# A change to a kernel

A Trainium2 kernel in raw Bass. Each change is traced through the code before it is run; then its result is given, and at the end why.

## The inputs

From the reference program:

~~~python
D_MODEL = 1024
BATCH = 1
SEQ = 256
DEPTH = 1
N_META = 16
EPS = 1e-5
SSD_HEAD_DIM = 64
SSD_WIDTH = D_MODEL
SSD_HEADS = SSD_WIDTH // SSD_HEAD_DIM
SSD_GROUPS = 2
SSD_STATE = 128
SSD_CONV = 4
SSD_CHUNK = 128
GLA_HEADS = 4
GLA_K_WIDTH = D_MODEL // 2
GLA_V_WIDTH = D_MODEL
GLA_KEY_DIM = GLA_K_WIDTH // GLA_HEADS
GLA_VAL_DIM = GLA_V_WIDTH // GLA_HEADS
GLA_RANK = 16
GLA_TAU = 16.0
GLA_CHUNK = 16
MIX_WIDTH = SSD_WIDTH + GLA_V_WIDTH
XBC_WIDTH = SSD_WIDTH + 2 * SSD_GROUPS * SSD_STATE
IN_WIDTH = SSD_WIDTH + XBC_WIDTH + SSD_HEADS + 2 * GLA_K_WIDTH + 2 * GLA_V_WIDTH + GLA_RANK
N_EXPERTS = 32
TOP_K = 4
D_FF = D_MODEL
SWIGLU_LIMIT = 7.0
SWIGLU_ALPHA = 1.702
MOE_BLOCK = 256
kernel_name = "hymba_ssd_gla_moe_block"
_drawn_inputs = setup_inputs
def setup_inputs(seed: int = 0) -> dict:
    key = jax.random.key(seed)
    ks = jax.random.split(key, 24)
    f32 = jnp.float32
    nrm = lambda k, shape, scale: jax.random.normal(k, shape, f32) * scale
    dt = jnp.exp(jax.random.uniform(ks[6], (DEPTH, SSD_HEADS), f32)
                 * (math.log(0.1) - math.log(1e-3)) + math.log(1e-3))
    return {
        'x': nrm(ks[0], (BATCH, SEQ, D_MODEL), 1.0),
        'meta_tokens': nrm(ks[1], (N_META, D_MODEL), 1.0),
        'mix_norm_w': 1.0 + nrm(ks[2], (DEPTH, D_MODEL), 0.02),
        'w_in': nrm(ks[3], (DEPTH, D_MODEL, IN_WIDTH), D_MODEL ** -0.5),
        'conv_w': nrm(ks[4], (DEPTH, SSD_CONV, XBC_WIDTH), SSD_CONV ** -0.5),
        'conv_b': nrm(ks[5], (DEPTH, XBC_WIDTH), 0.01),
        'dt_bias': dt + jnp.log(-jnp.expm1(-dt)),
        'a_log': jnp.log(jax.random.uniform(ks[7], (DEPTH, SSD_HEADS), f32, 1.0, 16.0)),
        'd_skip': 1.0 + nrm(ks[8], (DEPTH, SSD_HEADS), 0.1),
        'ssd_norm_w': 1.0 + nrm(ks[9], (DEPTH, SSD_WIDTH), 0.02),
        'w_decay_up': nrm(ks[10], (DEPTH, GLA_RANK, GLA_K_WIDTH), GLA_RANK ** -0.5),
        'b_decay': nrm(ks[11], (DEPTH, GLA_K_WIDTH), 0.01),
        'gla_norm_w': 1.0 + nrm(ks[12], (DEPTH, GLA_VAL_DIM), 0.02),
        'w_out': nrm(ks[13], (DEPTH, MIX_WIDTH, D_MODEL), MIX_WIDTH ** -0.5),
        'ffn_norm_w': 1.0 + nrm(ks[14], (DEPTH, D_MODEL), 0.02),
        'w_router': nrm(ks[15], (DEPTH, D_MODEL, N_EXPERTS), D_MODEL ** -0.5),
        'b_router': nrm(ks[16], (DEPTH, N_EXPERTS), 0.01),
        'w_gate_up': nrm(ks[17], (DEPTH, N_EXPERTS, D_MODEL, 2 * D_FF), D_MODEL ** -0.5),
        'b_gate_up': nrm(ks[18], (DEPTH, N_EXPERTS, 2 * D_FF), 0.01),
        'w_down': nrm(ks[19], (DEPTH, N_EXPERTS, D_FF, D_MODEL), D_FF ** -0.5),
        'b_down': nrm(ks[20], (DEPTH, N_EXPERTS, D_MODEL), 0.01),
        'final_norm_w': 1.0 + nrm(ks[21], (D_MODEL,), 0.02),
    }
def setup_inputs(seed=0):
    import zlib
    import numpy as np
    out = dict(_drawn_inputs(seed))
    spreads = {}
    factors = {'conv_b': 2.823,
     'b_decay': 5.173,
     'gla_norm_w': 2.747,
     'b_gate_up': 8.0,
     'b_down': 8.0,
     'final_norm_w': 7.57,
     'b_router': 2.935}
    for name, (base, spread) in spreads.items():
        noise = np.random.default_rng([zlib.crc32(name.encode()), seed]).standard_normal(out[name].shape)
        drawn = base * np.exp(spread * noise) if base else spread * noise
        out[name] = jnp.asarray(drawn.astype(out[name].dtype))
    for name, factor in factors.items():
        out[name] = (out[name] * factor).astype(out[name].dtype)
    return out
~~~

## The kernel

This version passes the check below. Parts that the changes do not touch are left out, as marked.

~~~python
from contextlib import ExitStack
import concourse.bass as bass
from concourse import mybir
F32 = mybir.dt.float32
F32R = mybir.dt.float32r
BF16 = mybir.dt.bfloat16
I32 = mybir.dt.int32
U32 = mybir.dt.uint32
ALU = mybir.AluOpType
ACT = mybir.ActivationFunctionType
AX_X = mybir.AxisListType.X
P = 128
D = 1024
KC = D // P
META = 16
SEQ = 256
T = META + SEQ
EPS = 1e-5
# ... lines 19 to 28 left out
GH = 4
CH = 16
NCH = T // CH
TAU = 16.0
NE = 32
TOPK = 4
LIMIT = 7.0
ALPHA = 1.702
# ... lines 37 to 43 stand in the diff
PACK = 416
PANELS = [XBC0 + D, XBC0, XBC0 + 512, Q0, K0, V0, V0 + 512, 0, 512, G0, G0 + 512]
NP = len(PANELS)
MIX_FILLS = NP + 4
FIRST = 8
NPJ = FIRST + 4 * NP
OWNER = "R" * 6 + "V" + "A" + "V" * 12 + "V" * 8 + "A" * 8 + "A" * 16
# ... lines 51 to 57 stand in the diff
def hybrid_moe_kernel(nc, x, meta, mix_w, w_in, conv_w, conv_b, dt_bias, a_log, d_skip, ssd_w, w_up,
                      b_decay, gla_w, w_out, ffn_w, w_router, b_router, w_gu, b_gu, w_dn, b_dn, fin_w, out):
    with ExitStack() as ctx:
        def sb(name, shape, dt=F32):
            return ctx.enter_context(nc.sbuf_tensor(name, shape, dt))
        def sem(name):
            return ctx.enter_context(nc.semaphore(name))
        def next_address():
            return -(-nc.sbuf_base // 32) * 32
        def over(name, shape, dt, address):
# ... lines 68 to 76 stand in the diff
        slot_no = sb("slot_no", [P, 2, SLOTS])
        par = sb("par", [P, P])
        small = sb("small", [P, 64])
        acsT = sb("acsT", [HEADS, 384])
# ... lines 81 to 90 stand in the diff
        wsm_parts = over("wsm_parts", [P, 2, 368], F32R, c_at)
        reg_v = sb("reg_v", [P, KC * T + P])
        reg_r = sb("reg_r", [P, 3 * D])
        reg_q = sb("reg_q", [P, GH * SEQ])
        reg_a = sb("reg_a", [P, 2 * GH * T])
        reg_s = sb("reg_s", [P, 6 * PACK])
        reg_m = sb("reg_m", [P, 16 * SEQ])
        tmp = sb("tmp", [P, 2, SEQ])
        sq = sb("sq", [P, 2, SEQ])
        par_rows = reg_v[:, 0:P]
        u_raw = reg_a[:, :].rearrange("p (k n) -> p k n", k=KC)
        wsm = reg_s[:, 4 * T:4 * T + 368]
        junk = reg_r[:, 0:D]
        headrow = reg_r[0:HEADS, D:3 * D].rearrange("p (h n) -> p h n", h=HEADS)
        resets = reg_s[:, 0:GH * T]
        dta = reg_m[0:HEADS, 0:4 * T].rearrange("p (a n) -> p a n", a=4)
        wup = reg_m[0:RANK, 4 * T:4 * T + 512]
# ... lines 108 to 114 stand in the diff
        kx = reg_x[:, :].rearrange("p (b h n) -> p b h n", b=2, h=GH)
        mh = uh[:, :, 0:SEQ]
        ml = ul[:, :, 0:SEQ]
        xbc = reg_c[:, 0:12 * T].rearrange("p (c n) -> p c n", c=12)
        vT = reg_v[:, 0:KC * T].rearrange("p (c n) -> p c n", c=KC)
# ... lines 120 to 128 left out
        mixed = reg_m[:, :].rearrange("p (c n) -> p c n", c=16)
# ... lines 130 to 146 left out
        before = tmp[:, 1, 0:P]
# ... lines 148 to 165 left out
        bk = [ctx.enter_context(nc.psum_tensor(f"bank{i}", [P, 512], F32)) for i in range(8)]
# ... lines 167 to 176 left out
        filled = [sem(f"filled{i}") for i in range(RING)]
        used = sem("used")
        consts = sem("consts")
# ... lines 180 to 191 left out
        wh_a = sem("wh_a")
        wl_v = sem("wl_v")
        wl_g = sem("wl_g")
        half_t = sem("half_t")
        mh_a = sem("mh_a")
        ml_g = sem("ml_g")
        wo_t = sem("wo_t")
        par_t = sem("par_t")
        pj_full = sem("pj_full")
        pj_v = sem("pj_v")
        pj_a = sem("pj_a")
# ... lines 203 to 214 left out
        xs_v = sem("xs_v")
# ... lines 216 to 226 left out
        sc_v = sem("sc_v")
        o_t = sem("o_t")
        o_a = sem("o_a")
# ... lines 230 to 235 stand in the diff
        h_v = sem("h_v")
        xn_v = sem("xn_v")
        xt_t = sem("xt_t")
# ... lines 239 to 267 left out
        def panel_halves(n):
            m = n - FIRST
            slot = ring[:, (m // 4) % MRING, :]
            if n < NPJ:
                w = slot.rearrange("p (k c) -> p k c", k=KC)[:, :, (m % 4) * P:(m % 4 + 1) * P]
                return w[:, 0:4, :], w[:, 4:8, :]
            w = slot[:, (m % 4) * D:(m % 4 + 1) * D]
            return w[:, 0:512].rearrange("p (k c) -> p k c", k=4), w[:, 512:D].rearrange("p (k c) -> p k c", k=4)
# ... lines 276 to 282 stand in the diff
        def sweeps(eng, one_sweep, most_ready):
            one_sweep(0)
            eng.wait_ge(table_v, most_ready)
            count = eng.value_load(most[0:1, 0:1])
# ... lines 287 to 293 stand in the diff
        def _(sp):
            sp.dma_start(x_rows, x[0].rearrange("(t p) n -> p t n", p=P)).then_inc(x_in, 16)
            sp.dma_start(meta_rows, meta).then_inc(x_in, 16)
            sp.wait_ge(cleared, 1)
            small_cols = wsm[:, 0:KC * 32].rearrange("p (k n) -> p k n", k=KC)
            sp.dma_start(small_cols[:, :, 0:HEADS],
# ... lines 300 to 302 left out
            sp.wait_ge(par_in, 6 * 16)
            sp.wait_ge(small_in, 4 * 16)
            for f in range(MIX_FILLS):
                if f >= MRING:
                    sp.wait_ge(pj_full, FIRST + 4 * (f - MRING + 1))
                if f < NP:
                    c = PANELS[f]
                    sp.dma_start(ring[:, f % MRING, :].rearrange("p (k n) -> p k n", k=KC),
                                 w_in[0, :, c:c + 512].rearrange("(k p) n -> p k n", p=P)).then_inc(filled[f % MRING], 16)
                else:
                    r = (f - NP) * 512
                    sp.dma_start(ring[:, f % MRING, :].rearrange("p (k n) -> p k n", k=4),
                                 w_out[0, r:r + 512, :].rearrange("(k p) n -> p k n", p=P)).then_inc(filled[f % MRING], 16)
# ... lines 316 to 324 stand in the diff
                            dst = slot.rearrange("p (k n) -> p k n", k=2)
# ... lines 326 to 332 stand in the diff
            sp.wait_ge(stored, 16)
        @block.gpsimd
        def _(pool):
            g = nc.gpsimd
            g.memset(ident[:, :], 0.0).then_inc(consts, 1)
            g.memset(ones[:, :], 1.0).then_inc(consts, 1)
            g.memset(par_rows[:, :], 0.0).then_inc(consts, 1)
            pool.wait_ge(consts, 3)
# ... lines 341 to 348 stand in the diff
                                pattern=[[1, TILES[t][1]]], channel_multiplier=-1).then_inc(consts, 1)
            g.affine_select(out=resets.rearrange("p (c n) -> p c n", n=CH), in_=resets.rearrange("p (c n) -> p c n", n=CH),
                            compare_op=ALU.is_gt, fill=0.0, base=0, pattern=[[0, GH * NCH], [1, CH]],
                            channel_multiplier=0).then_inc(consts, 1)
            g.iota(slot_no[:, :, :], [[0, 2], [1, SLOTS]], base=0, channel_multiplier=0,
                   allow_small_or_imprecise_dtypes=True).then_inc(consts, 1)
# ... lines 355 to 375 stand in the diff
                    if c >= 2:
                        pool.wait_ge(ss_t, c - 1)
                    g.tensor_tensor(sq[:, c % 2, :], mixed[:, c, :], mixed[:, c, :], ALU.mult).then_inc(sq_g, 1)
                if n == ZZ + 1:
                    pool.wait_ge(y_v, 8)
                    g.dma_start(ffnw, ffn_w.broadcast_to([P, D])).then_inc(ffnw_in, 16)
# ... lines 382 to 389 left out
                if GG + 1 <= n < GG + 5:
                    for c in (2 * (n - GG - 1), 2 * (n - GG - 1) + 1):
                        pool.wait_ge(o_a, c + 1)
                        pool.wait_ge(ss_t, c + 7)
                        g.tensor_tensor(sq[:, c % 2, :], mixed[:, 8 + c, :], mixed[:, 8 + c, :], ALU.mult).then_inc(sq_g, 1)
                if n == NPJ:
                    pool.wait_ge(z_v, 16)
                    g.dma_start(wr, w_router[0].rearrange("(k p) n -> p k n", p=P)).then_inc(router_in, 16)
                    g.dma_start(br, b_router.broadcast_to([P, NE])).then_inc(router_in, 16)
# ... lines 399 to 403 left out
                if k >= 0:
                    pool.wait_ge(mh_a, k + 1)
                    if k >= 8:
                        pool.wait_ge(wo_t, k - 7)
                    g.tensor_tensor(ml[:, k % 8, :], mixed[:, k, :], mh[:, k % 8, :].bitcast(F32), ALU.subtract).then_inc(ml_g, 1)
            pool.wait_ge(wo_t, 16)
            g.dma_start(finw, fin_w.unsqueeze(0).broadcast_to([P, D])).then_inc(finw_in, 16)
        @block.tensor
        def _(pe):
            mm = nc.tensor.matmul
            tr = nc.tensor.transpose
            pe.wait_ge(consts, 4)
            pe.wait_ge(par_in, 6 * 16)
            tr(bk[7][:, 0:P], par_rows[:, :], ident[:, :]).then_inc(par_t, 1)
            for n in range(6):
# ... lines 419 to 422 left out
                for j in range(4):
                    c = (4 * (n % 2) + j) * P
                    if t == 0:
                        last = tr(bk[n % 2][:, j * P:j * P + META], meta_rows[:, c:c + P], ident[0:META, 0:META])
                    else:
                        last = tr(bk[n % 2][:, j * P:(j + 1) * P], x_rows[:, t - 1, c:c + P], ident[:, :])
                last.then_inc(pj_full, 1)
# ... lines 430 to 441 stand in the diff
            for n in (6, 7):
                bank_free(n)
                for k in range(KC):
                    c = slice(32 * k + 16 * (n - 6), 32 * k + 16 * (n - 6) + P)
                    last = split_mm(bk[n % 2][:, 0:T], (wsm_parts[:, 0, c], wsm_parts[:, 1, c]), (uh[:, k, :], ul[:, k, :]),
                                    k == 0, k == KC - 1)
                last.then_inc(pj_full, 1)
# ... lines 449 to 453 left out
            def decay_up():
                pe.wait_ge(pj_a, 1)
                pe.wait_ge(small_in, 64)
                for h in range(GH):
                    if h >= 2:
                        pe.wait_ge(dec_v, h - 1)
                    mm(bk[2 + h % 2][:, 0:T], wup[:, h * P:(h + 1) * P], alr, start=True, stop=True).then_inc(dec_t, 1)
# ... lines 461 to 475 left out
            def xs_rows(g):
# ... lines 477 to 480 left out
                if g >= 2:
                    pe.wait_ge(xs_v, g - 1)
# ... lines 483 to 486 left out
            def head_step(s):
                if s < HEADS:
                    if s >= 2:
                        pe.wait_ge(seg_v, 3 * (s - 1))
                    else:
                        pe.wait_ge(dec_v, GH)
                        pe.wait_ge(cols_v, 4)
                    mm(bk[2 + s % 2][:, 0:SEQ], headrow[:, s, :], acsT[:, META:T], start=True, stop=True).then_inc(bc_t, 1)
                if s >= 2:
# ... lines 496 to 499 left out
                    if h == 0:
                        pe.wait_ge(xs_v, 6)
# ... lines 502 to 507 left out
            def v_to_rows(g):
                t, half = g // 2, g % 2
                if g == 0:
                    pe.wait_ge(pj_a, freed(VV + 7, "A"))
# ... lines 512 to 518 left out
            def gla_scores(j):
                pe.wait_ge(kx_v, j)
                if j == 1:
                    pe.wait_ge(y_v, 8)
                for h in range(GH):
                    q = qd[:, h, (j - 1) * CH:j * CH]
                    for t in range(3):
                        c0, n, q0 = TILES[t]
                        if (j - 1) * CH >= q0:
                            c = c0 + (j - 1) * CH - q0
                            last = mm(bk[SCB[h]][:, c:c + CH], kx[:, j % 2, h, t * P:(t + 1) * P], q, start=True, stop=True)
                last.then_inc(kx_t, 1)
            def gla_out(i):
                h = i // 2
                pe.wait_ge(sc_v, GH)
                if i == 0:
                    pe.wait_ge(vt_a, 6)
                if i >= 2:
                    pe.wait_ge(o_a, i - 1)
                for t in range(3):
                    cols, q = tile_queries(t)
                    last = mm(bk[2 + i % 2][:, q], v_rows[:, t, i * P:(i + 1) * P], sc[:, h, cols],
                              start=(t == 0), stop=(t == 2), skip_group_check=True)
# ... lines 542 to 555 stand in the diff
                t0 = 0 if n < QQ or KK <= n < ZZ else META
                for half, low in ((0, wl_v), (1, wl_g)):
# ... lines 558 to 565 stand in the diff
                if n == 14:
                    key_columns()
                if n == 18:
                    c_times_b()
                if n in (20, 21):
                    for g in range(3 * (n - 20), 3 * (n - 19)):
                        xs_rows(g)
                for s in HEAD_STEPS.get(n, ()):
# ... lines 574 to 581 stand in the diff
                    gla_out(i)
                if n in (GG, GG + 1):
                    sum_squares(6 + n - GG)
# ... lines 585 to 593 stand in the diff
                    cols = slice(half * 512, (half + 1) * 512)
                    for t in range(2):
# ... lines 596 to 603 stand in the diff
                t, half = i // 2, i % 2
                pe.wait_ge(xn_v, t + 1)
                for j in range(4):
                    c = (4 * half + j) * P
                    last = tr(bk[i][:, j * P:(j + 1) * P], xn[:, t, c:c + P], ident[:, :])
# ... lines 609 to 624 left out
            tr(bk[3][0:NE, P:2 * P], gates[:, 1, 0:NE], ident[:, :]).then_inc(rank_t, 1)
# ... lines 626 to 642 left out
            def sweep(p):
                if isinstance(p, int):
                    pe.wait_ge(part_a, 3)
                gather(p * (NE + 1) + 1)
# ... lines 647 to 654 stand in the diff
                            for up in range(2):
                                for half in range(2):
                                    last = mm(bk[up][half * SLOTS:(half + 1) * SLOTS, :], xg[:, k, :],
                                              w[:, kk, up * D + half * 512:up * D + (half + 1) * 512],
                                              start=(k == 0), stop=False, skip_group_check=True)
                        last.then_inc(used, 1)
# ... lines 661 to 674 left out
                    for j in range(4):
                        last = tr(bk[3][:, j * P:(j + 1) * P], actS[:, j * P:(j + 1) * P], ident[:, :])
                    last.then_inc(at_t, 1)
# ... lines 678 to 685 stand in the diff
                                last = mm(bk[2][half * SLOTS:(half + 1) * SLOTS, :], actT[:, j, i - 4, :],
                                          w[:, j, half * 512:(half + 1) * 512],
                                          start=(i == 4 and j == 0), stop=(i == 5 and j == 3), skip_group_check=True)
                        last.then_inc(used if i == 4 else yd_t, 1)
                    pe.wait_ge(ys_a, e + (p * NE + 1))
                    for t in range(2):
                        for half in range(2):
# ... lines 693 to 695 left out
                            if t == half == 0:
                                last.then_inc(used, 1)
# ... lines 698 to 700 left out
        def _(act):
            a = nc.scalar
            def copy(out, in_):
                return a.activation(out, in_, ACT.Copy)
            act.wait_ge(consts, 3)
            r = 0
            for src, n in ((mix_w.rearrange("a (c p) -> (a c) p", p=P), 8),
# ... lines 708 to 712 left out
                act.dma_start(par_rows[r:r + n, :], src).then_inc(par_in, 16)
# ... lines 714 to 725 left out
            a.activation(ssx[:, 3:6], ssx[:, 3:6], ACT.Sqrt).then_inc(ssx_a, 1)
            act.wait_ge(small_in, 64)
            a.activation(small[0:HEADS, 2:3], small[0:HEADS, 1:2], ACT.Exp).then_inc(sp_a, 1)
            for n in range(6):
# ... lines 730 to 732 left out
                copy(uh[:, 4 * (n % 2):4 * (n % 2) + 4, c:c + w], u_raw[:, 4 * (n % 2):4 * (n % 2) + 4, c:c + w]).then_inc(high_a, 1)
                if n == 1:
                    act.wait_ge(wsm_in, 32)
                    copy(wsm_parts[:, 0, :], wsm).then_inc(wsm_a, 1)
            def high_halves(n):
                m = n - FIRST
# ... lines 739 to 752 stand in the diff
            copy(alr, bk[1][0:RANK, 0:T]).then_inc(pj_a, 1)
            high_halves(FIRST + 2)
            act.wait_ge(sp_v, 1)
# ... lines 756 to 758 left out
            for n in range(FIRST + 3, FIRST + 7):
                high_halves(n)
            act.wait_ge(dec_v, 5)
# ... lines 762 to 783 stand in the diff
                for s in HEAD_STEPS.get(n, ()):
                    if s < HEADS:
                        act.wait_ge(seg_v, 3 * (s + 1))
                        a.activation(seg[:, s % 2, :], seg[:, s % 2, :], ACT.Exp).then_inc(exp_a, 1)
                if n >= ZZ:
                    act.wait_ge(pj_full, n + 1)
                    if n >= ZZ + 2:
                        act.wait_ge(z_v, n - ZZ - 1)
                    a.activation(tmp[:, n % 2, :], bk[n % 2][:, 0:SEQ], ACT.Silu).then_inc(pj_a, 1)
                if ZZ <= n < ZZ + 6:
                    g = n - ZZ
                    act.wait_ge(vt_t, g + 1)
                    copy(v_rows[:, g // 2, (g % 2) * 512:(g % 2 + 1) * 512], bk[5][:, :]).then_inc(vt_a, 1)
                for i in OT_STEPS.get(n, ()):
# ... lines 798 to 812 stand in the diff
                a.activation(spare, x_rows[:, t, :], ACT.Square, accum_out=ssx[:, t:t + 1]).then_inc(ssx_a, 1)
                act.wait_ge(ssx_a, 5 + t)
            act.wait_ge(ssx_v, 2)
            a.activation(ssx[:, 2:4], ssx[:, 2:4], ACT.Sqrt).then_inc(ssx_a, 1)
# ... lines 817 to 820 left out
            copy(parts[:, 0, :, :], xn).then_inc(part_a, 1)
            act.wait_ge(part_v, 1)
            copy(parts[:, 1, :, :], xn).then_inc(part_a, 1)
            act.wait_ge(part_v, 2)
            copy(parts[:, 2, :, :], xn).then_inc(part_a, 1)
# ... lines 826 to 828 left out
            def sweep(p):
                act.wait_ge(gath_t, p * (NE + 1) + 1)
                copy(xg, bk[3][:, :].rearrange("p (k s) -> p k s", k=KC)).then_inc(xg_a, 1)
                with act.Fori(0, NE) as e:
# ... lines 833 to 835 left out
                    copy(gT, bk[2][:, 0:2 * P]).then_inc(gt_a, 1)
                    act.wait_ge(gath_t, e + (p * (NE + 1) + 2))
                    copy(xg, bk[3][:, :].rearrange("p (k s) -> p k s", k=KC)).then_inc(xg_a, 1)
                    act.wait_ge(yd_t, e + (p * NE + 1))
                    copy(yS, bk[2][:, :]).then_inc(ys_a, 1)
# ... lines 841 to 846 left out
            a.activation(ssx[:, 2:4], ssx[:, 2:4], ACT.Sqrt).then_inc(fin_a, 1)
        @block.vector
        def _(dve):
            v = nc.vector
            links = [0]
            def link(ins):
                links[0] += 1
                ins.then_inc(v_link, 1)
                dve.wait_ge(v_link, links[0])
# ... lines 856 to 864 left out
            v.tensor_scalar(ssx[:, 3:6], ssx[:, 0:3], 1.0 / D, EPS, ALU.mult, ALU.add).then_inc(ssx_v, 1)
            dve.wait_ge(ssx_a, 4)
            link(v.reciprocal(ssx[:, 3:6], ssx[:, 3:6]))
            v.tensor_scalar(meta_rows, meta_rows, ssx[0:META, 3:4], None, ALU.mult).then_inc(x_norm, 1)
            for t in range(2):
                v.tensor_scalar(x_rows[:, t, :], x_rows[:, t, :], ssx[:, 4 + t:5 + t], None, ALU.mult).then_inc(x_norm, 1)
# ... lines 871 to 876 stand in the diff
                dve.wait_ge(high_a, n + 1)
# ... lines 878 to 887 stand in the diff
                w = META if t == 0 else P
                c = 0 if t == 0 else META + (t - 1) * P
                dve.wait_ge(pj_full, n + 1)
                v.tensor_tensor(u_raw[:, k0:k0 + 4, c:c + w], bk[n % 2][:, :].rearrange("p (k n) -> p k n", k=4)[:, :, 0:w],
                                par[:, k0:k0 + 4].unsqueeze(2).broadcast_to([P, 4, w]), ALU.mult).then_inc(raw_v, 1)
                if n >= 1:
                    low_u(n - 1)
                if n == 2:
                    dve.wait_ge(wsm_a, 1)
                    v.tensor_tensor(wsm_parts[:, 1, :], wsm, wsm_parts[:, 0, :].bitcast(F32), ALU.subtract).then_inc(wsm_v, 1)
# ... lines 898 to 900 left out
            dve.wait_ge(pj_full, 7)
            dve.wait_ge(small_in, 64)
            v.tensor_scalar(dta[:, 0, :], bk[0][0:HEADS, 0:T], small[0:HEADS, 0:1], None, ALU.add).then_inc(pj_v, 1)
            dve.wait_ge(pj_v, 1)
            v.scalar_tensor_tensor(dta[:, 1, :], dta[:, 0, :], -1.0, dta[:, 0, :], ALU.mult, ALU.max).then_inc(sp_v, 1)
            dve.wait_ge(par_t, 2)
            link(v.tensor_copy(par[:, 82:90], bk[7][:, P:P + 8]))
            def conv(n):
# ... lines 909 to 911 left out
                dve.wait_ge(pj_full, n + 1)
# ... lines 913 to 917 left out
                v.scalar_tensor_tensor(o[:, 3:], bank[:, 0:T - 3], par[:, 8 + c:9 + c], o[:, 3:],
                                       ALU.mult, ALU.add).then_inc(pj_v, 1)
                dve.wait_ge(pj_v, freed(n, "V"))
# ... lines 921 to 931 left out
            v.scalar_tensor_tensor(dtT[:, 0:T], dta[:, 0, :], 0.0, dta[:, 3, :], ALU.max, ALU.add).then_inc(cols_v, 1)
# ... lines 933 to 936 left out
            v.tensor_tensor_scan(acsT[:, 0:T], dta[:, 1, :], dta[:, 0, :], 0.0, ALU.mult, ALU.add).then_inc(cols_v, 1)
            conv(12)
            for h in range(GH):
                dve.wait_ge(dec_t, h + 1)
                v.tensor_scalar(ga[:, h * T:(h + 1) * T], bk[2 + h % 2][:, 0:T], par[:, 76 + h:77 + h], None, ALU.add).then_inc(dec_v, 1)
            dve.wait_ge(dec_v, 4)
            v.scalar_tensor_tensor(gb, ga, -1.0, ga, ALU.mult, ALU.max).then_inc(dec_v, 1)
            conv(13)
            dve.wait_ge(dec_a, 2)
            dve.wait_ge(consts, ALL_CONSTS)
            v.scalar_tensor_tensor(gc, ga, 0.0, gb, ALU.min, ALU.subtract).then_inc(dec_v, 1)
            dve.wait_ge(dec_v, 6)
            v.tensor_tensor_scan(ga, resets, gc, 0.0, ALU.mult, ALU.add).then_inc(dec_v, 1)
# ... lines 950 to 958 left out
            v.tensor_tensor(g_chunks, ends.unsqueeze(2).broadcast_to([P, GH * NCH, CH]), g_chunks, ALU.subtract).then_inc(dec_v, 1)
            for n in (16, 17, 18):
                conv(n)
            for g in range(2):
# ... lines 963 to 968 stand in the diff
                v.tensor_tensor(dtx[:, t, half * 512:(half + 1) * 512].rearrange("p (h n) -> p h n", h=8),
                                bk[4 + g % 2][:, :].rearrange("p (h n) -> p h n", h=8),
                                keycols[:, 3 + t, 8 * half:8 * half + 8].unsqueeze(2).broadcast_to([P, 8, HD]),
                                ALU.mult).then_inc(xs_v, 1)
            def head_step(s):
                if s < HEADS:
# ... lines 975 to 979 left out
                    for t in range(3):
                        cols, q = tile_queries(t)
                        v.scalar_tensor_tensor(seg[:, s % 2, cols], bk[2 + s % 2][:, q], keycols[:, t, s:s + 1],
                                               minmask[:, cols], ALU.subtract, ALU.min).then_inc(seg_v, 1)
                if 1 <= s <= HEADS:
# ... lines 985 to 988 left out
                    v.tensor_tensor(hm[:, h % 2, :], seg[:, h % 2, :], cb[:, h // 8, :], ALU.mult).then_inc(m_v, 1)
                if s >= 2 and s % 2:
                    c = (s - 3) // 2
                    dve.wait_ge(y_t, 2 * c + 2)
                    v.scalar_tensor_tensor(mixed[:, c, :], xbc[:, c, META:], par[:, 82 + c:83 + c],
                                           bk[6 + c % 2][:, 0:SEQ], ALU.mult, ALU.add).then_inc(y_v, 1)
            def decayed_keys(j):
# ... lines 996 to 998 left out
                if j >= 2:
                    dve.wait_ge(kx_v, j - 1)
                    n = CH * (j - 1)
                    v.tensor_tensor(kx[:, b, :, 0:n], kx[:, 1 - b, :, 0:n],
                                    dec[:, :, j - 1:j].broadcast_to([P, GH, n]), ALU.mult)
# ... lines 1004 to 1010 stand in the diff
                    dve.wait_ge(dec_a, 6)
                    v.scalar_tensor_tensor(qd[:, h, :], bk[n % 2][:, 0:SEQ], float(P) ** -0.5, gb[:, h * T + META:(h + 1) * T],
                                           ALU.mult, ALU.mult).then_inc(pj_v, 1)
                if KK <= n < VV:
                    h = n - KK
                    dve.wait_ge(pj_full, n + 1)
                    v.tensor_tensor(gc[:, h * T:(h + 1) * T], bk[n % 2][:, 0:T], gc[:, h * T:(h + 1) * T], ALU.mult)
                    v.tensor_tensor(ga[:, h * T:(h + 1) * T], bk[n % 2][:, 0:T], ga[:, h * T:(h + 1) * T], ALU.mult).then_inc(pj_v, 1)
# ... lines 1019 to 1021 left out
                for s in HEAD_STEPS.get(n, ()):
                    head_step(s)
# ... lines 1024 to 1042 stand in the diff
                    dve.wait_ge(sq_g, 9 + c)
                    v.scalar_tensor_tensor(mixed[:, 8 + c, :], mixed[:, 8 + c, :], par[:, 80 + c % 2:81 + c % 2],
# ... lines 1045 to 1066 stand in the diff
            dve.wait_ge(wo_t, 16)
            dve.wait_ge(x_again, 16)
            for t in range(2):
# ... lines 1070 to 1073 left out
            v.tensor_scalar(ssx[:, 2:4], ssx[:, 0:2], 1.0 / D, EPS, ALU.mult, ALU.add).then_inc(ssx_v, 1)
# ... lines 1075 to 1077 left out
            for t in range(2):
                v.scalar_tensor_tensor(xn[:, t, :], x_rows[:, t, :], ssx[:, 2 + t:3 + t], ffnw, ALU.mult, ALU.mult).then_inc(xn_v, 1)
            dve.wait_ge(xt_t, 4)
            dve.wait_ge(xn_v, 2)
            for i in range(2):
                dve.wait_ge(part_a, i + 1)
                v.tensor_tensor(xn, xn, parts[:, i, :, :], ALU.subtract).then_inc(part_v, 1)
# ... lines 1085 to 1091 left out
            v.tensor_scalar(ssx[:, 4:6], m8[:, :, 0], -1.0, None, ALU.mult).then_inc(top_v, 1)
# ... lines 1093 to 1122 left out
            v.tensor_copy(gatesT[:, :], bk[3][0:NE, 0:SEQ]).then_inc(table_v, 1)
# ... lines 1124 to 1127 left out
            def sweep(p):
# ... lines 1129 to 1135 left out
                with dve.Fori(0, NE) as e:
                    dve.wait_ge(gu_t, e + (p * NE + 1))
                    v.tensor_copy(esel, ident[:, bass.ds(e, 1)].broadcast_to([P, SLOTS])).then_inc(esel_v, 1)
# ... lines 1139 to 1149 left out
                    v.scalar_tensor_tensor(upS, upS, 1.0, gateS, ALU.add, ALU.mult).then_inc(clip_v, 1)
                    dve.wait_ge(clip_v, e * 3 + (p * NE * 3 + 3))
                    dve.wait_ge(sig_a, e + (p * NE + 1))
                    v.tensor_tensor(actS, upS, sigS, ALU.mult).then_inc(act_v, 1)
# ... lines 1154 to 1163 left out
            v.tensor_scalar(ssx[:, 2:4], ssx[:, 0:2], 1.0 / D, EPS, ALU.mult, ALU.add).then_inc(fin_v, 1)
# ... lines 1165 to 1167 left out
            for t in range(2):
                v.scalar_tensor_tensor(xn[:, t, :], x_rows[:, t, :], ssx[:, 2 + t:3 + t], finw, ALU.mult, ALU.mult).then_inc(fin_v, 1)
# ... lines 1170 to 1191 left out
~~~

## The check

Each version is built for the chip and then run in the instruction-level simulator with its race detector on. The run must end, and the outputs must be finite and agree with the reference within bounds. A version can fail by a data race, a semaphore race, a deadlock, NaN or inf, wrong values, a read of memory that it has not written, or a refusal by the build. The simulator fills memory that was never written with NaN and refuses most reads of bytes that still belong to an earlier tile.

## Change 1, to the kernel above

~~~diff
--- before.py
+++ after.py
@@ -37,7 +37,8 @@
 SLOTS = 64
 SWEEPS = SEQ // SLOTS
 RING = 6
-MRING = RING - 1
+MRING = RING - 2
+SPLITS = 3
 SLOT = 4096
 CAUSAL = 1e30
 TILES = [(0, 256, 0), (256, 144, 112), (400, 16, 240)]
@@ -51,7 +52,8 @@
 B_C, XS, QQ, KK, VV, ZZ, GG = 8, 12, 20, 24, 28, 36, 44
 HEAD_STEPS = {n: [n - 21] for n in range(21, 33)}
 HEAD_STEPS.update({33: [12, 13], 34: [14, 15], 35: [16, 17]})
-GLA_STEPS = {36 + i: range(1 + 4 * i, 5 + 4 * i) for i in range(4)}
+GLA_STEPS = {37 + i: range(1 + 4 * i, 5 + 4 * i) for i in range(4)}
+RSTD_AT = ((2, 0), (2, 1), (3, 0), (3, 1), (0, 0), (0, 1))
 OT_STEPS = {41: [0, 1], 42: [2, 3, 4], 43: [5, 6, 7]}
 def freed(n, owner):
     return OWNER[:n + 1].count(owner)
@@ -68,9 +70,10 @@
             return nc.alloc_sbuf_tensor_at(name, shape, dt, offset=address)
         ring = sb("ring", [P, MRING, SLOT])
         split_at = next_address()
-        wh = sb("wh", [P, 2, D], F32R)
-        wl = sb("wl", [P, 2, D], F32R)
-        last_slot = over("last_slot", [P, SLOT], F32, split_at)
+        wh = sb("wh", [P, SPLITS, D], F32R)
+        wl = sb("wl", [P, SPLITS, D], F32R)
+        ul = sb("ul", [P, KC, T], F32R)
+        last_slots = over("last_slots", [P, 2, SLOT], F32, split_at)
         ident = sb("ident", [P, P])
         ones = sb("ones", [P, P])
         minmask = sb("minmask", [P, PACK])
@@ -81,10 +84,12 @@
         keycols = sb("keycols", [P, 6, HEADS])
         dec = sb("dec", [P, GH, NCH])
         ssx = sb("ssx", [P, 8])
+        one_col = sb("one_col", [P, 2 * GH - 1])
+        one_row = sb("one_row", [GH, GH, P])
+        rstd = sb("rstd", [GH, 2, SEQ])
         reg_x = sb("reg_x", [P, 3 * D])
         u_at = next_address()
         uh = sb("uh", [P, KC, T], F32R)
-        ul = sb("ul", [P, KC, T], F32R)
         xnT = over("xnT", [P, KC, SEQ], F32, u_at)
         c_at = next_address()
         reg_c = sb("reg_c", [P, 12 * T + P])
@@ -108,7 +113,6 @@
         spread = reg_m[0:HEADS, 4 * T + 512:4 * T + 512 + D]
         dtT = reg_q[0:HEADS, 0:384]
         alr = reg_q[0:RANK, 384:384 + T]
-        rstd = reg_s[:, 0:6 * SEQ].rearrange("p (a n) -> p a n", a=6)
         x_rows = reg_x[:, 0:2 * D].rearrange("p (t n) -> p t n", t=2)
         meta_rows = reg_x[0:META, 2 * D:3 * D]
         dtx = reg_x[:, :].rearrange("p (t n) -> p t n", t=3)
@@ -230,6 +234,8 @@
         z_v = sem("z_v")
         sq_g = sem("sq_g")
         ss_t = sem("ss_t")
+        rec_v = sem("rec_v")
+        rstd_t = sem("rstd_t")
         ms_v = sem("ms_v")
         ms_a = sem("ms_a")
         mix_v = sem("mix_v")
@@ -276,7 +282,10 @@
         def halves(t, b):
             return (t[:, b, 0:512].rearrange("p (k c) -> p k c", k=4), t[:, b, 512:D].rearrange("p (k c) -> p k c", k=4))
         def chunk_slot(i):
-            return (ring[:, (MIX_FILLS + i) % MRING, :], 16 * ((MIX_FILLS + i) // MRING + 1)) if i < MRING else (last_slot[:, :], 16)
+            if i >= MRING:
+                return last_slots[:, i - MRING, :], filled[i], 16
+            f = MIX_FILLS + i
+            return ring[:, f % MRING, :], filled[f % MRING], 16 * (f // MRING + 1)
         def tile_queries(t):
             c0, n, q0 = TILES[t]
             return slice(c0, c0 + n), slice(q0, SEQ)
@@ -287,7 +296,7 @@
             with eng.If(count > SLOTS):
                 with eng.Fori(1, SWEEPS) as p:
                     one_sweep(p)
-        ALL_CONSTS = 12
+        ALL_CONSTS = 14
         MOST = 4
         block = ctx.enter_context(nc.Block())
         @block.sync
@@ -316,9 +325,9 @@
             def sweep(p):
                 with sp.Fori(0, NE) as e:
                     for i in range(RING):
-                        slot, _ = chunk_slot(i)
+                        slot, full, _ = chunk_slot(i)
                         sp.wait_ge(used, e * RING + (p * NE * RING + i + 1))
-                        if i == MRING and isinstance(p, int):
+                        if i >= MRING and isinstance(p, int):
                             sp.wait_ge(wo_t, 16)
                         if i < 4:
                             src = w_gu[0, bass.ds(e, 1), i * 256:(i + 1) * 256, :].rearrange("o (k p) n -> p (o k) n", p=P)
@@ -326,7 +335,7 @@
                         else:
                             src = w_dn[0, bass.ds(e, 1), (i - 4) * 512:(i - 3) * 512, :].rearrange("o (k p) n -> p (o k) n", p=P)
                             dst = slot.rearrange("p (k n) -> p k n", k=4)
-                        sp.dma_start(dst, src).then_inc(filled[i], 16)
+                        sp.dma_start(dst, src).then_inc(full, 16)
             sweeps(sp, sweep, MOST)
             sp.wait_ge(fin_v, 4)
             sp.dma_start(out[0].rearrange("(t p) n -> p t n", p=P), xn).then_inc(stored, 16)
@@ -341,8 +350,10 @@
             g.affine_select(out=ident[:, :], in_=ident[:, :], compare_op=ALU.not_equal, fill=1.0, base=0,
                             pattern=[[-1, P]], channel_multiplier=1).then_inc(consts, 1)
             g.memset(minmask[:, :], 0.0).then_inc(consts, 1)
+            g.memset(one_col[:, :], 0.0).then_inc(consts, 1)
             g.memset(resets, 1.0).then_inc(consts, 1)
-            pool.wait_ge(consts, 6)
+            pool.wait_ge(consts, 7)
+            g.memset(one_col[:, GH - 1:GH], 1.0).then_inc(consts, 1)
             for t, base in enumerate((META, 0, 0)):
                 cols, _ = tile_queries(t)
                 g.affine_select(out=minmask[:, cols], in_=minmask[:, cols], compare_op=ALU.is_ge, fill=-CAUSAL, base=base,
@@ -355,21 +366,15 @@
             g.iota(expert_no[:, :], [[1, NE]], base=0, channel_multiplier=0,
                    allow_small_or_imprecise_dtypes=True).then_inc(consts, 1)
             def low_half(n):
-                b = n % 2
+                b = n % SPLITS
                 pool.wait_ge(wh_a, 2 * (n - FIRST) + 2)
-                if n - 2 >= FIRST:
-                    pool.wait_ge(pj_full, n - 1)
+                if FIRST + SPLITS <= n < NPJ + SPLITS:
+                    pool.wait_ge(pj_full, n - SPLITS + 1)
+                if n >= NPJ + SPLITS:
+                    pool.wait_ge(wo_t, n - NPJ - SPLITS + 1)
                 g.tensor_tensor(halves(wl, b)[1], panel_halves(n)[1], halves(wh, b)[1].bitcast(F32), ALU.subtract).then_inc(wl_g, 1)
             for n in range(FIRST, NPJ + 16):
-                if n < NPJ:
-                    low_half(n)
-                else:
-                    pool.wait_ge(wh_a, 2 * (n - FIRST) + 2)
-                    if n - 2 < NPJ:
-                        pool.wait_ge(pj_full, n - 1)
-                    else:
-                        pool.wait_ge(wo_t, n - 1 - NPJ)
-                    g.tensor_tensor(halves(wl, n % 2)[1], panel_halves(n)[1], halves(wh, n % 2)[1].bitcast(F32), ALU.subtract).then_inc(wl_g, 1)
+                low_half(n)
                 c = n - ZZ - 1
                 if 0 <= c < 8:
                     pool.wait_ge(z_v, c + 1)
@@ -430,12 +435,10 @@
             def bank_free(n):
                 owner = OWNER[n - 2]
                 pe.wait_ge({"R": raw_v, "V": pj_v, "A": pj_a}[owner], freed(n - 2, owner))
-            def split_mm(o, w_parts, u_parts, first, final, at_start=None):
+            def split_mm(o, w_parts, u_parts, first, final, marks=()):
                 (w0, w1), (u0, u1) = w_parts, u_parts
-                ins = mm(o, w0, u0, start=first, stop=False)
-                if at_start:
-                    ins.then_inc(at_start, 1)
-                mm(o, w0, u1, start=False, stop=False)
+                for ins, mark in zip((mm(o, w0, u0, start=first, stop=False), mm(o, w0, u1, start=False, stop=False)), marks):
+                    ins.then_inc(mark, 1)
                 return mm(o, w1, u0, start=False, stop=final)
             pe.wait_ge(low_v, 6)
             pe.wait_ge(wsm_v, 1)
@@ -542,14 +545,20 @@
                 last.then_inc(o_t, 1)
             def sum_squares(c):
                 pe.wait_ge(sq_g, c + 1)
-                if c < 8:
-                    if c == 0:
-                        pe.wait_ge(xs_v, 6)
-                    o, first, final = bk[4][:, (c // 4) * SEQ:(c // 4 + 1) * SEQ], c % 4 == 0, c % 4 == 3
-                else:
-                    h = (c - 8) // 2
-                    o, first, final = bk[6 + h // 2][:, (h % 2) * SEQ:(h % 2 + 1) * SEQ], c % 2 == 0, c % 2 == 1
-                mm(o, ones[:, :], sq[:, c % 2, :], start=first, stop=final).then_inc(ss_t, 1)
+                if c == 0:
+                    pe.wait_ge(xs_v, 6)
+                    pe.wait_ge(consts, ALL_CONSTS)
+                row, b = (c // 4, 4) if c < 8 else ((c - 8) // 2, 6)
+                mm(bk[b][0:GH, 0:SEQ], one_col[:, GH - 1 - row:2 * GH - 1 - row], sq[:, c % 2, :],
+                   start=(c % 8 == 0), stop=(c % 8 == 7)).then_inc(ss_t, 1)
+            def spread_rstd():
+                pe.wait_ge(o_a, 8)
+                bank_free(NPJ)
+                for i, (b, half) in enumerate(RSTD_AT):
+                    kind, row = (0, i) if i < 2 else (1, i - 2)
+                    pe.wait_ge(rec_v, kind + 1)
+                    mm(bk[b][:, half * SEQ:(half + 1) * SEQ], one_row[:, row, :], rstd[:, kind, :],
+                       start=True, stop=True).then_inc(rstd_t, 1)
             for n in range(FIRST, NPJ):
                 m = n - FIRST
                 bank_free(n)
@@ -558,8 +567,10 @@
                     pe.wait_ge(low, m + 1)
                     for k in range(4):
                         u = 4 * half + k
-                        last = split_mm(bk[n % 2][:, 0:T - t0], (halves(wh, n % 2)[half][:, k, :], halves(wl, n % 2)[half][:, k, :]),
+                        last = split_mm(bk[n % 2][:, 0:T - t0], (halves(wh, n % SPLITS)[half][:, k, :], halves(wl, n % SPLITS)[half][:, k, :]),
                                         (uh[:, u, t0:], ul[:, u, t0:]), u == 0, u == KC - 1)
+                        if k % 2 and n in GLA_STEPS:
+                            gla_scores(GLA_STEPS[n][2 * half + k // 2])
                     last.then_inc((half_t, pj_full)[half], 1)
                 if n == 12:
                     decay_up()
@@ -574,8 +585,6 @@
                     head_step(s)
                 if ZZ <= n < ZZ + 6:
                     v_to_rows(n - ZZ)
-                for j in GLA_STEPS.get(n, ()):
-                    gla_scores(j)
                 if ZZ + 2 <= n < ZZ + 8:
                     sum_squares(n - ZZ - 2)
                 for i in OT_STEPS.get(n, ()):
@@ -585,9 +594,10 @@
                 if GG + 2 <= n < GG + 6:
                     sum_squares(8 + 2 * (n - GG - 2))
                     sum_squares(9 + 2 * (n - GG - 2))
+            spread_rstd()
             for k in range(16):
                 n = NPJ + k
-                b = n % 2
+                b = n % SPLITS
                 pe.wait_ge(ml_g, k + 1)
                 for half, low in ((0, wl_v), (1, wl_g)):
                     pe.wait_ge(low, n - FIRST + 1)
@@ -596,8 +606,8 @@
                         toks = slice(t * P, (t + 1) * P)
                         last = split_mm(bk[4 + 2 * t + half][:, :], (mh[:, k % 8, toks], ml[:, k % 8, toks]),
                                         (wh[:, b, cols], wl[:, b, cols]), k == 0, k == 15,
-                                        used if (k, half, t) == (15, 1, 1) else None)
-                        if half and t == 0 and k in (0, 3, 7, 11, 15):
+                                        (used, used) if (k, half, t) == (15, 1, 1) else ())
+                        if half and t == 0 and k in (3, 7, 11, 15):
                             last.then_inc(used, 1)
                     last.then_inc((half_t, wo_t)[half], 1)
             for i in range(4):
@@ -647,8 +657,8 @@
                 with pe.Fori(0, NE) as e:
                     pe.wait_ge(xg_a, e + (p * (NE + 1) + 1))
                     for i in range(4):
-                        slot, first_fill = chunk_slot(i)
-                        pe.wait_ge(filled[i], e * 16 + (p * NE * 16 + first_fill))
+                        slot, full, first_fill = chunk_slot(i)
+                        pe.wait_ge(full, e * 16 + (p * NE * 16 + first_fill))
                         w = slot.rearrange("p (k n) -> p k n", k=2)
                         for kk in range(2):
                             k = 2 * i + kk
@@ -678,8 +688,8 @@
                     pe.wait_ge(at_v, e + (p * NE + 1))
                     pe.wait_ge(gt_a, e + (p * NE + 1))
                     for i in range(4, 6):
-                        slot, first_fill = chunk_slot(i)
-                        pe.wait_ge(filled[i], e * 16 + (p * NE * 16 + first_fill))
+                        slot, full, first_fill = chunk_slot(i)
+                        pe.wait_ge(full, e * 16 + (p * NE * 16 + first_fill))
                         w = slot.rearrange("p (k n) -> p k n", k=4)
                         for j in range(4):
                             for half in range(2):
@@ -739,14 +749,14 @@
                 if m % 4 == 0:
                     act.wait_ge(filled[m // 4 % MRING], 16 * (m // 4 // MRING + 1))
                 for half in range(2):
-                    if m >= 2:
+                    if m >= SPLITS:
                         if half == 0:
-                            act.wait_ge(half_t, m - 1)
-                        elif n - 2 < NPJ:
-                            act.wait_ge(pj_full, n - 1)
+                            act.wait_ge(half_t, m - SPLITS + 1)
+                        elif n - SPLITS < NPJ:
+                            act.wait_ge(pj_full, n - SPLITS + 1)
                         else:
-                            act.wait_ge(wo_t, n - 1 - NPJ)
-                    copy(halves(wh, n % 2)[half], panel_halves(n)[half]).then_inc(wh_a, 1)
+                            act.wait_ge(wo_t, n - SPLITS - NPJ + 1)
+                    copy(halves(wh, n % SPLITS)[half], panel_halves(n)[half]).then_inc(wh_a, 1)
             high_halves(FIRST)
             high_halves(FIRST + 1)
             act.wait_ge(pj_full, 8)
@@ -762,22 +772,24 @@
             a.activation(gb, gb, ACT.Exp, scale=-1.0).then_inc(dec_a, 1)
             act.wait_ge(dec_a, 1)
             a.activation(gb, gb, ACT.Ln, bias=1.0).then_inc(dec_a, 1)
+            high_halves(FIRST + 7)
             act.wait_ge(dec_v, 7)
             a.activation(gb, ga, ACT.Exp, scale=1.0 / TAU).then_inc(dec_a, 1)
             a.activation(gc, ga, ACT.Exp, scale=-1.0 / TAU).then_inc(dec_a, 1)
-            high_halves(FIRST + 7)
             high_halves(FIRST + 8)
+            high_halves(FIRST + 9)
             act.wait_ge(dec_v, 9)
             a.activation(ga, ga, ACT.Exp, scale=1.0 / TAU).then_inc(dec_a, 1)
             a.activation(dec[:, :, :], dec[:, :, :], ACT.Exp, scale=1.0 / TAU).then_inc(dec_a, 1)
             for i in range(12):
-                if i in (4, 6, 8, 10):
-                    high_halves(FIRST + 9 + (i - 4) // 2)
+                if i in (4, 7, 10):
+                    high_halves(FIRST + 9 + (i - 1) // 3)
                 c = (8 + i) % 12
                 act.wait_ge(conv_v, i + 1)
                 a.activation(xbc[:, c, :], xbc[:, c, :], ACT.Silu).then_inc(silu_a, 1)
+            high_halves(QQ + 1)
             for n in range(QQ, NPJ):
-                high_halves(n + 1)
+                high_halves(n + 2)
                 if VV <= n < ZZ:
                     act.wait_ge(pj_full, n + 1)
                     copy(vT[:, n - VV, :], bk[n % 2][:, 0:T]).then_inc(pj_a, 1)
@@ -798,15 +810,16 @@
                     act.wait_ge(o_t, i + 1)
                     copy(mixed[:, 8 + i, :], bk[2 + i % 2][:, 0:SEQ]).then_inc(o_a, 1)
                 if n == GG + 5:
-                    act.wait_ge(ms_v, 3)
-                    a.activation(rstd, rstd, ACT.Sqrt).then_inc(ms_a, 1)
+                    for i in range(2):
+                        act.wait_ge(ms_v, i + 1)
+                        a.activation(rstd[:, i, :], rstd[:, i, :], ACT.Sqrt).then_inc(ms_a, 1)
             for k in range(16):
                 act.wait_ge(mix_v, k + 1)
                 if k >= 8:
                     act.wait_ge(wo_t, k - 7)
                 copy(mh[:, k % 8, :], mixed[:, k, :]).then_inc(mh_a, 1)
-                if k < 15:
-                    high_halves(NPJ + k + 1)
+                if k < 14:
+                    high_halves(NPJ + k + 2)
             spare = reg_m[:, 8 * SEQ:8 * SEQ + D]
             act.wait_ge(h_v, 4)
             for t in range(2):
@@ -871,6 +884,7 @@
             dve.wait_ge(consts, 4)
             v.tensor_copy(spread.rearrange("p (h n) -> p h n", h=HEADS),
                           ident[0:HEADS, 0:HEADS].unsqueeze(2).broadcast_to([HEADS, HEADS, HD]))
+            v.tensor_copy(one_row[:, :, :], ident[0:GH, 0:GH].unsqueeze(2).broadcast_to([GH, GH, P]))
             v.tensor_copy(headrow[:, :, :], ident[0:HEADS, 0:HEADS].unsqueeze(2).broadcast_to([HEADS, HEADS, P])).then_inc(cols_v, 1)
             def low_u(n):
                 k0, c, w = 4 * (n % 2), 0 if n < 2 else META + (n // 2 - 1) * P, META if n < 2 else P
@@ -878,10 +892,10 @@
                 v.tensor_tensor(ul[:, k0:k0 + 4, c:c + w], u_raw[:, k0:k0 + 4, c:c + w],
                                 uh[:, k0:k0 + 4, c:c + w].bitcast(F32), ALU.subtract).then_inc(low_v, 1)
             def low_half(n):
-                m, b = n - FIRST, n % 2
+                m, b = n - FIRST, n % SPLITS
                 dve.wait_ge(wh_a, 2 * m + 1)
-                if m >= 2:
-                    dve.wait_ge(half_t, m - 1)
+                if m >= SPLITS:
+                    dve.wait_ge(half_t, m - SPLITS + 1)
                 v.tensor_tensor(halves(wl, b)[0], panel_halves(n)[0], halves(wh, b)[0].bitcast(F32), ALU.subtract).then_inc(wl_v, 1)
             for n in range(6):
                 t, k0 = n // 2, 4 * (n % 2)
@@ -963,6 +977,7 @@
                 dve.wait_ge(cb_t, g + 1)
                 v.tensor_copy(cb[:, g, :], bk[4 + g][:, 0:PACK]).then_inc(cb_v, 1)
             conv(19)
+            low_half(QQ + 1)
             def xs_rows(g):
                 t, half = g // 2, g % 2
                 dve.wait_ge(xs_t, g + 1)
@@ -1004,7 +1019,7 @@
                 v.tensor_copy(kx[:, b, :, CH * (j - 1):CH * j], by_head(ga)[:, :, CH * (j - 1):CH * j])
                 v.tensor_copy(kx[:, b, :, CH * j:CH * (j + 1)], by_head(gc)[:, :, CH * j:CH * (j + 1)]).then_inc(kx_v, 1)
             for n in range(QQ, NPJ):
-                low_half(n + 1)
+                low_half(n + 2)
                 if QQ <= n < KK:
                     h = n - QQ
                     dve.wait_ge(pj_full, n + 1)
@@ -1024,19 +1039,23 @@
                 if n == ZZ:
                     dve.wait_ge(y_t, HEADS)
                     link(v.memset(reg_x[:, :], 0.0))
-                if ZZ <= n < GG:
-                    c = n - ZZ
-                    dve.wait_ge(pj_a, freed(n, "A"))
-                    v.tensor_tensor(mixed[:, c, :], mixed[:, c, :], tmp[:, n % 2, :], ALU.mult).then_inc(z_v, 1)
                 for j in GLA_STEPS.get(n, ()):
                     decayed_keys(j)
                 if n == 40:
                     dve.wait_ge(kx_t, NCH - 1)
                     for h, b in enumerate((2, 3, 6, 7)):
                         v.scalar_tensor_tensor(sc[:, h, :], minmask[:, :], 0.0, bk[b][:, 0:PACK], ALU.is_ge, ALU.mult).then_inc(sc_v, 1)
+                if ZZ <= n < GG:
+                    c = n - ZZ
+                    dve.wait_ge(pj_a, freed(n, "A"))
+                    v.tensor_tensor(mixed[:, c, :], mixed[:, c, :], tmp[:, n % 2, :], ALU.mult).then_inc(z_v, 1)
                 if n == 42:
                     dve.wait_ge(vt_t, 6)
                     v.memset(bgu, 0.0).then_inc(zeroed, 1)
+                if n == GG + 6:
+                    for i in range(2):
+                        dve.wait_ge(ms_a, i + 1)
+                        v.reciprocal(rstd[:, i, :], rstd[:, i, :]).then_inc(rec_v, 1)
                 if n >= GG:
                     c = n - GG
                     dve.wait_ge(pj_a, freed(n, "A"))
@@ -1045,22 +1064,23 @@
                                            tmp[:, n % 2, :], ALU.mult, ALU.mult).then_inc(z_v, 1)
                 if n == GG + 5:
                     dve.wait_ge(ss_t, 16)
-                    for i, (b, width) in enumerate(((4, 512), (6, 256), (7, 256))):
-                        v.tensor_scalar(rstd[:, 2 * i:2 * i + 2, :].rearrange("p a n -> p (a n)"), bk[b][:, :], 1.0 / width, EPS,
+                    for i, (b, width) in enumerate(((4, 512), (6, 256))):
+                        v.tensor_scalar(rstd[:, i, :], bk[b][0:GH, 0:SEQ], 1.0 / width, EPS,
                                         ALU.mult, ALU.add).then_inc(ms_v, 1)
-            dve.wait_ge(ms_a, 1)
-            link(v.reciprocal(rstd, rstd))
             for c in range(16):
+                i = c // 4 if c < 8 else c // 2 - 2
+                b, half = RSTD_AT[i]
+                dve.wait_ge(rstd_t, i + 1)
+                r = bk[b][:, half * SEQ:(half + 1) * SEQ]
                 if c < 8:
-                    v.scalar_tensor_tensor(mixed[:, c, :], mixed[:, c, :], par[:, 68 + c:69 + c], rstd[:, c // 4, :],
+                    v.scalar_tensor_tensor(mixed[:, c, :], mixed[:, c, :], par[:, 68 + c:69 + c], r,
                                            ALU.mult, ALU.mult).then_inc(mix_v, 1)
                 else:
                     if c == 8:
                         dve.wait_ge(z_v, 16)
-                    v.tensor_tensor(mixed[:, c, :], mixed[:, c, :], rstd[:, c // 2 - 2, :], ALU.mult).then_inc(mix_v, 1)
+                    v.tensor_tensor(mixed[:, c, :], mixed[:, c, :], r, ALU.mult).then_inc(mix_v, 1)
                 if c >= 2:
-                    low_half(NPJ + c - 1)
-            low_half(NPJ + 15)
+                    low_half(NPJ + c)
             dve.wait_ge(ss_t, 16)
             v.memset(rank[:, :, :], -1.0)
             link(v.memset(gates[:, :, :], 0.0))
~~~

### Trace

1. Diff by hunk.
- Constants: `MRING` 5 to 4, `SPLITS = 3`, `GLA_STEPS` from 37, `RSTD_AT` over banks 2, 3, 0.
- SBUF: `wh`/`wl` triple, `ul` moves behind `wl`, `last_slots` holds two slots over them; `one_col`, `one_row`, `rstd` are new.
- Semaphores `rec_v`, `rstd_t`; `chunk_slot` also returns the fill semaphore; `ALL_CONSTS` 14.
- Pool: `one_col` memsets, one merged `low_half`.
- PE: `marks`, `sum_squares` into four rows of banks 4 and 6, `spread_rstd`, `gla_scores` inside panels, new `used` marks.
- ACT: deeper `high_halves`, two Sqrt. DVE: `one_row`, `low_half(n + 2)`, z after the keys, reciprocals at 50, `r` read from PSUM.

2. Overlay: `wh` 12288 + `wl` 12288 + `ul` 8*272*4 = 8704 gives 33280 bytes per partition; `last_slots` needs 32768, so it ends inside `ul`. Chunks 4 and 5 wait `used` and `sp.wait_ge(wo_t, 16)`, after the last read of `wh`, `wl` and `ml`. `xnT` takes 8192 bytes of the 8704 of `uh`. The ring gives up 16384 bytes and the additions are about 12.3 KB, so space shrinks. Views in omitted lines cannot be checked.

3. Ring counts. `MIX_FILLS` = 15. Chunk 0 is f=15, slot 3, count 16*(3+1)=64; fills 3, 7, 11, 15 give 64. Chunk 1 is f=16, slot 0, count 80; fills 0, 4, 8, 12, 16 give 80. Chunks 4 and 5 use `filled[4]`, `filled[5]` from zero, count 16. Slot 3 holds `w_out` panels k=0..3, and the first `used` comes at k=3, half 1, after both low halves were waited on. Then k=7, 11, 15 give 2, 3, 4, and `(used, used)` gives 5 and 6. Six equals `RING`; this closes.

4. Does `zip` with empty `marks` drop a matmul? The tuple of two `mm` calls is built before `zip` runs, so both are issued.

5. Halves coverage. ACT: 8, 9, 10, 11..14, 15, 16, 17, then i=4, 7, 10 give 18, 19, 20, then 21, then n+2 gives 22..53, then k=0..13 gives 54..67. DVE: `conv` evidently covers up to 20 (the body is omitted), then 21, 22..53, and `NPJ + c` for c=2..15 gives 54..67. Pool goes 8..67. Reuse for n waits on panel n-3: `pj_full >= n-2` or `wo_t >= n-NPJ-2`, both exact.

6. Can the early order hang? `high_halves(15)` now precedes `wait_ge(dec_v, 7)`; its second half needs `pj_full` 13, panel 12, whose halves were made earlier. `high_halves(17)` needs panel 14, whose halves are also earlier. `high_halves(21)` follows silu 11, which needs `conv(19)`; DVE's `low_half(21)` comes after that. No cycle in the printed lines.

7. GLA trips. Panel 37 issues j=1, 2 in half 0 and 3, 4 in half 1; panel 40 issues 13..16. Scores need `kx_v`, from DVE iteration n. That iteration starts with `low_half(n + 2)`, needing `half_t` of panel n-1, and the previous z needs only panel n-1's silu. At n=40 `kx_t` 16 is awaited before z, while PE finishes panel 40 from keys already issued. Pool's `low_half(n)` sits behind `z_v` n-37, from iteration n-2. No cycle. The scores use banks 2, 3, 6, 7 while the panel accumulates in bank 0 or 1, so `start` does not clear the open group.

8. Constants on Pool: 3, ident 4, minmask 5, `one_col` 6, resets 7, wait 7, the one 8, three masks 11, resets 12, two iotas 14. PE waits `ALL_CONSTS` at c=0. Slice `[3-row : 7-row]` puts column 3 at output row `row`; the other rows add zero.

9. `sum_squares`: bank 4 starts at c=0 and stops at 7; bank 6 at 8 and 15. DVE reads after `ss_t` 16. Rows 2, 3 of bank 4 are written zeros, so Sqrt and reciprocal see EPS and stay finite. `ms_v`, `ms_a`, `rec_v` are chained per kind.

10. `spread_rstd`: `one_row[k, row, m]` is `ident[k, row]`, so row `row` is copied to 128 partitions. Indices i=0,1 (kind 0) and 2..5 (kind 1) match `c // 4` and `c // 2 - 2`. Old readers of banks 2 and 3 close by `o_a` 8, of bank 0 by `bank_free(52)`, which is panel 50's silu. The second `start=True` in a bank clears bits only; the Trainium skill's PSUM page says the data stay.

11. Who orders the two halves of one bank? PE issues i=0 to `bk[2][:, 0:256]` and i=1 to `bk[2][:, 256:512]`, each `.then_inc(rstd_t, 1)`, and i=1 waits only `rec_v` 1, already met. DVE at c=0 does `dve.wait_ge(rstd_t, 1)` and reads `bk[2][:, 0:256]` on all 128 partitions. Value 1 says only that i=0 is done. The write of i=1 goes to the same bank and quadrants, with no edge to that read either way. The same holds for bank 3 (c=8, `rstd_t` 3, against i=3) and bank 0 (c=12, `rstd_t` 5, against i=5).

12. Could another wait close it? Before c=0 DVE waits `pj_a` for panel 51, which PE finished before `spread_rstd`; that says nothing of i=1. ACT's silu and the last z may delay the read past i=1, but that is duration, not order. The bytes are disjoint, yet the Trainium skill's PSUM page states that a TensorE write and a VectorE read in one bank and quadrant at once collide even at disjoint columns, and asks for a guard by bank. Elsewhere in the printed lines `gla_out`, the broadcasts and `decay_up` alternate banks 2 and 3 for 256 or 272 columns.

13. Later places. `mh` and `ml` overwrite `uh`/`ul` after `mix_v`, which follows `rstd_t` and so panel 51. The `w_out` groups reuse banks 4 and 6 after `ml_g`, behind the `ms_v` reads. DVE takes one PSUM input per instruction. These close.

14. Weighing. Counts, slots, overlays and waits close as far as printed. What remains is the half-bank read at `rstd_t` 1, 3, 5 beside the next matmul into the same bank: unordered on every schedule, colliding in time only on some. The forecast is a PSUM bank conflict reported as a race, with real doubt, since the columns are disjoint and the delays on DVE favour a clean run if the check looks only at bytes or at simulated time.

Verdict before the run: it fails with a data race (chance of passing: 46 in 100).

### Result

The version failed with a data race.

~~~text
PsumBankConflict: PSUM bank conflict (core 0): DVE READ(bank2) and the earlier PE WRITE(bank2) both use PSUM bank 2, partitions 0-31, and nothing orders them: the earlier instruction is PE instruction #1411 and engine DVE is only synchronized with PE instructions through #1410.
Prior Instruction I-2217 :  PE Matmult wait:S[rec_v]>=1 out=[dt.float32@bank2_set+256:[[512, 128], [1, 256]]] in=[dt.float32@rstd_set:[[512, 4], [1, 256]], dt.float32@one_row_set+128:[[512, 4], [1, 128]]] start_tensor_calc=True stop_tensor_calc=True tile_size=(32, 128) tile_position=(0, 0)  update:S[rstd_t]++1
Current Instruction I-4213 : DVE TensorScalarPtr wait:S[rstd_t]>=1 out=[dt.float32@reg_m_set:[[4096, 128], [1, 256]]] in=[dt.float32@reg_m_set:[[4096, 128], [1, 256]], dt.float32@par_set+68:[[128, 128], [1, 1]], dt.float32@bank2_set:[[512, 128], [1, 256]]] op0=AluOpType.mult reverse0=False op1=AluOpType.mult reverse1=False apply_transpose=False is_tensor_scalar_addr=False is_scalar_tensor_tensor=True is_tensor_tensor_scan=False negate_second_output=False  update:S[mix_v]++1
~~~

## Trying a fix

Step 11 found this fault. PE #1411, I-2217, is the i=1 write to `bank2` at column 256; DVE I-4213 waits `rstd_t` 1, so only through #1410. The repair must make each read wait for its bank's second matmul: counts 2, 4, 6, covering banks 3 and 0 too.

~~~diff
--- before.py
+++ after.py
@@ -1071,5 +1071,5 @@
                 i = c // 4 if c < 8 else c // 2 - 2
                 b, half = RSTD_AT[i]
-                dve.wait_ge(rstd_t, i + 1)
+                dve.wait_ge(rstd_t, 2 * (i // 2) + 2)
                 r = bk[b][:, half * SEQ:(half + 1) * SEQ]
                 if c < 8:
~~~

The six matmuls fill banks 2, 3 and 0 in pairs, so counts 2, 4 and 6 come after both writes of the bank that is read. The matmul for i=1 needs only `rec_v` 1, and the later ones `rec_v` 2. DVE has issued both reciprocals in iteration 50, before this loop, so no cycle arises. No space changes. The remaining risk is a second fault in left-out lines or in the reordered panels, which the first stop may have hidden. Chance of passing: 85 in 100.

The patched version passed the check.

The run confirms that waiting for both matmuls of a bank orders the reads; the patched version was not run on a chip. It cures the fault and gives up the overlap of the c=0 read with the second matmul into bank 2. "The repair must make each read wait" is too wide: the reads at c=0 to 3 alone lacked order. Counts 4 and 6 add none, and the run did not test them alone.

## Why change 1 failed

PSUM is guarded by bank and quadrant, so a reader of one half needs an order against another engine's write to the other half in the same quadrants. Before the change the loop read `rstd` from SBUF, and the PSUM reads that fed it waited `ss_t` 16, after the last of those writes.

Banks 3 and 0 did not have this gap. At c=3 `low_half(NPJ + c)` waits `half_t` for 45. Panels 8 to 51 give 44 increments, and the 45th is that of `w_out` panel k=0, which PE issues after all six broadcasts. The reads from c=8 on therefore already followed them.

A chip can be harmed: the Trainium skill's PSUM page states that a TensorE write and a VectorE read in one bank and quadrant at once raise `PSUM_COLLISION`, even at disjoint columns, with wrong data mostly read. Whether the two would overlap in time there is not run.

The trace in hindsight. The forecast was right, and step 11 decided it for bank 2. Step 12 rightly refused delay as order. Step 14's doubt, whether the check "looks only at bytes or at simulated time", is settled: it objects to a shared bank with nothing ordering the pair.

Step 11 is false where it says that the same holds for banks 3 and 0, and step 14 repeats this with `rstd_t` 3 and 5. The wait on `half_t` 45 at c=3 orders those reads, and step 12 looked only at waits before c=0. Step 5 relied on the omitted body of `conv` for the panels up to 20; step 2 left views in omitted lines open.

To carry over. When a change packs two matmul outputs into one PSUM bank and counts each separately, check that a read of one half on another engine is ordered, before or after, against the write to the other half in that bank and quadrant, not just against the write of its own columns. The order may also come from another wait, as `half_t` 45 gave it for banks 3 and 0.
